# A change to a kernel

A Trainium2 kernel in Tile for eight cores. Each change is traced through the code before it is run; then its result is given, and at the end why.

## The reference

~~~python
import jax, jax.numpy as jnp
from jax import lax
import numpy as np
D_MODEL = 1024
BATCH = 1
SEQ = 1024
DEPTH = 1
CHUNK = 64
MIX_WIDTH = D_MODEL
CONV_WIDTH = MIX_WIDTH // 2
RET_WIDTH = MIX_WIDTH - CONV_WIDTH
RET_HEADS = 4
RET_HEAD_DIM = RET_WIDTH // RET_HEADS
CONV_KERNEL = 31
D_FF = 4 * D_MODEL
ROPE_BASE = 10000.0
EPS = 1e-6
IN_WIDTH = 2 * CONV_WIDTH + 4 * RET_WIDTH
kernel_name = "hybrid_conv_retention_encoder"
def rms_norm(x, g):
    xf = x.astype(jnp.float32)
    y = xf * lax.rsqrt(jnp.mean(xf * xf, axis=-1, keepdims=True) + EPS)
    return (y * g.astype(jnp.float32)).astype(x.dtype)
def layer_norm(x, g, b):
    xf = x.astype(jnp.float32)
    mu = jnp.mean(xf, axis=-1, keepdims=True)
    var = jnp.mean(jnp.square(xf - mu), axis=-1, keepdims=True)
    y = (xf - mu) * lax.rsqrt(var + EPS)
    return (y * g.astype(jnp.float32) + b.astype(jnp.float32)).astype(x.dtype)
def conv_group(u, w_dw, b_dw, ln_g, ln_b):
    a, gate = jnp.split(u, 2, axis=-1)
    h = a * jax.nn.sigmoid(gate)
    h = lax.conv_general_dilated(
        h, w_dw[:, None, :], window_strides=(1,),
        padding=[(CONV_KERNEL - 1, 0)],
        dimension_numbers=("NWC", "WIO", "NWC"),
        feature_group_count=CONV_WIDTH) + b_dw
    h = layer_norm(h, ln_g, ln_b)
    return jax.nn.silu(h)
def rotary(x, cos, sin):
    x1, x2 = jnp.split(x, 2, axis=-1)
    c = cos[None, :, None, :]
    s = sin[None, :, None, :]
    return jnp.concatenate([x1 * c - x2 * s, x1 * s + x2 * c], axis=-1)
def chunk_retention(q, k, v):
    b, s, h, d = q.shape
    n = s // CHUNK
    dt = q.dtype
    q = q.reshape(b, n, CHUNK, h, d)
    k = k.reshape(b, n, CHUNK, h, d)
    v = v.reshape(b, n, CHUNK, h, d)
    log_gamma = jnp.log(1.0 - jnp.exp2(-5.0 - jnp.arange(h, dtype=jnp.float32)))
    idx = jnp.arange(CHUNK, dtype=jnp.float32)
    dist = jnp.abs(idx[:, None] - idx[None, :])
    d_intra = jnp.exp(log_gamma[:, None, None] * dist[None]).astype(dt)
    w_key = jnp.exp(log_gamma[:, None] * (CHUNK - 1 - idx)[None]).astype(dt)
    w_qry = jnp.exp(log_gamma[:, None] * (idx + 1.0)[None]).astype(dt)
    g_chunk = jnp.exp(log_gamma * CHUNK).astype(dt)[None, :, None, None]
    scores = jnp.einsum("bnihd,bnjhd->bnhij", q, k) * d_intra
    o_intra = jnp.einsum("bnhij,bnjhe->bnihe", scores, v)
    kv = jnp.einsum("bnjhd,hj,bnjhe->nbhde", k, w_key, v)
    def step(state, kv_c):
        return state * g_chunk + kv_c, state
    _, s_prev = lax.scan(step, jnp.zeros((b, h, d, d), dt), kv)
    o_inter = jnp.einsum("bnihd,hi,nbhde->bnihe", q, w_qry, s_prev)
    return (o_intra + o_inter).reshape(b, s, h, d)
def retention_group(q, k, v, g, norm_g, cos, sin):
    b, s, _ = q.shape
    q = rotary(q.reshape(b, s, RET_HEADS, RET_HEAD_DIM), cos, sin)
    k = rotary(k.reshape(b, s, RET_HEADS, RET_HEAD_DIM), cos, sin) * (RET_HEAD_DIM ** -0.5)
    v = v.reshape(b, s, RET_HEADS, RET_HEAD_DIM)
    o = chunk_retention(q, k, v)
    o = rms_norm(o, norm_g.reshape(RET_HEADS, RET_HEAD_DIM))
    return o.reshape(b, s, RET_WIDTH) * jax.nn.silu(g)
def setup_float32(seed: int = 0) -> dict:
    key = jax.random.key(0)
    ks = jax.random.split(key, 16)
    f32 = jnp.float32
    nrm = lambda k, shape, scale: jax.random.normal(k, shape, f32) * scale
    return {
        "x": nrm(ks[0], (BATCH, SEQ, D_MODEL), 1.0),
        "norm1_g": 1.0 + nrm(ks[1], (DEPTH, D_MODEL), 0.02),
        "w_in": nrm(ks[2], (DEPTH, D_MODEL, IN_WIDTH), D_MODEL ** -0.5),
        "conv_w": nrm(ks[3], (DEPTH, CONV_KERNEL, CONV_WIDTH), CONV_KERNEL ** -0.5),
        "conv_b": nrm(ks[4], (DEPTH, CONV_WIDTH), 0.02),
        "conv_ln_g": 1.0 + nrm(ks[5], (DEPTH, CONV_WIDTH), 0.02),
        "conv_ln_b": nrm(ks[6], (DEPTH, CONV_WIDTH), 0.02),
        "ret_norm_g": 1.0 + nrm(ks[7], (DEPTH, RET_WIDTH), 0.02),
        "w_out": nrm(ks[8], (DEPTH, MIX_WIDTH, D_MODEL), MIX_WIDTH ** -0.5),
        "norm2_g": 1.0 + nrm(ks[9], (DEPTH, D_MODEL), 0.02),
        "w_ff1": nrm(ks[10], (DEPTH, D_MODEL, D_FF), D_MODEL ** -0.5),
        "w_ff2": nrm(ks[11], (DEPTH, D_FF, D_MODEL), D_FF ** -0.5),
        "final_g": 1.0 + nrm(ks[12], (D_MODEL,), 0.02),
    }
def reference_float32(x, norm1_g, w_in, conv_w, conv_b, conv_ln_g, conv_ln_b, ret_norm_g,
              w_out, norm2_g, w_ff1, w_ff2, final_g):
    s = x.shape[1]
    pos = jnp.arange(s, dtype=jnp.float32)
    inv_freq = ROPE_BASE ** (-jnp.arange(0, RET_HEAD_DIM, 2, dtype=jnp.float32) / RET_HEAD_DIM)
    ang = pos[:, None] * inv_freq[None, :]
    cos = jnp.cos(ang).astype(x.dtype)
    sin = jnp.sin(ang).astype(x.dtype)
    split_at = [2 * CONV_WIDTH + i * RET_WIDTH for i in range(4)]
    for l in range(DEPTH):
        h = rms_norm(x, norm1_g[l])
        u = h @ w_in[l]
        u_conv, q, k, v, g = jnp.split(u, split_at, axis=-1)
        a_out = conv_group(u_conv, conv_w[l], conv_b[l], conv_ln_g[l], conv_ln_b[l])
        b_out = retention_group(q, k, v, g, ret_norm_g[l], cos, sin)
        x = x + jnp.concatenate([a_out, b_out], axis=-1) @ w_out[l]
        h = rms_norm(x, norm2_g[l])
        x = x + jnp.square(jax.nn.relu(h @ w_ff1[l])) @ w_ff2[l]
    return rms_norm(x, final_g)
_first_inputs = setup_float32
def setup_float32(seed=0):
    import zlib
    import numpy as np
    out = dict(_first_inputs(seed))
    spreads = {}
    factors = {'norm1_g': 2.859,
     'conv_b': 15.958,
     'conv_ln_g': 46.488,
     'conv_ln_b': 52.475,
     'ret_norm_g': 20.415,
     'norm2_g': 10.484,
     'final_g': 8.263}
    for name, (base, spread) in spreads.items():
        noise = np.random.default_rng([zlib.crc32(name.encode()), seed]).standard_normal(out[name].shape)
        drawn = base * np.exp(spread * noise) if base else spread * noise
        out[name] = __import__('jax').numpy.asarray(drawn.astype(out[name].dtype))
    for name, factor in factors.items():
        out[name] = (out[name] * factor).astype(out[name].dtype)
    return out
_narrow_inputs = setup_float32
def setup_float32(seed=0):
    out = dict(_narrow_inputs(seed))
    wider = {'conv_ln_g': 4.18, 'conv_ln_b': 3.82, 'ret_norm_g': 3.73, 'final_g': 3.23}
    for name, times in wider.items():
        mean = out[name].mean()
        out[name] = (mean + times * (out[name] - mean)).astype(out[name].dtype)
    return out
_drawn_inputs = setup_float32
def setup_float32(seed=0):
    import zlib
    import numpy as np
    out = dict(_drawn_inputs(seed))
    spreads = {}
    factors = {}
    for name, (base, spread) in spreads.items():
        noise = np.random.default_rng([zlib.crc32(name.encode()), seed]).standard_normal(out[name].shape)
        drawn = base * np.exp(spread * noise) if base else spread * noise
        out[name] = __import__('jax').numpy.asarray(drawn.astype(out[name].dtype))
    for name, factor in factors.items():
        out[name] = (out[name] * factor).astype(out[name].dtype)
    return out
def setup_inputs():
    return {k: jnp.asarray(v).astype(jnp.bfloat16) for k, v in setup_float32(0).items()}
def reference(**inputs):
    out = reference_float32(**{k: v.astype(jnp.float32) for k, v in inputs.items()})
    return jax.tree.map(lambda v: v.astype(jnp.bfloat16), out)
~~~

## The kernel

This version passes the check below.

~~~python
import numpy as np
import ml_dtypes
import concourse.bass as bass
from concourse import mybir
from concourse.libnrt import (
    get_dma_mask_from_physical,
    logical_to_physical_core_id,
    PhysicalAddress,
)
BF = mybir.dt.bfloat16
F32 = mybir.dt.float32
ALU = mybir.AluOpType
ACTF = mybir.ActivationFunctionType
ENG = mybir.EngineType
EPS = 1e-6
S, D, H, HD = 1024, 1024, 4, 128
NT = 31
P = 128
FF_LOC = 2048
PH = ((0, 64, 2, 0), (64, 32, 4, 512), (96, 32, 4, 768))
def input_shard_spec():
    return {
        "w_ff1": (None, None, "hbm"),
        "w_ff2": (None, "hbm", None),
    }
TA = 128 + 64 + 16 + 24 + 62
TB = 512 + 512 + 256
def _block(r):
    return r ^ 1
def _tables():
    pos = np.arange(S, dtype=np.float64)
    inv = 10000.0 ** (-np.arange(0, HD, 2, dtype=np.float64) / HD)
    ang = pos[:, None] * inv[None, :]
    lg = np.log(1.0 - np.exp2(-5.0 - np.arange(H, dtype=np.float64)))
    gq = np.exp(lg[None, :] * (pos[:, None] - 512.0))
    gk = np.exp(-lg[None, :] * (pos[:, None] - 512.0)) * HD ** -0.5
    j = np.arange(P)[:, None]
    i = np.arange(P)[None, :]
    ta = np.zeros((8, P, TA))
    tb = np.zeros((8, P, TB))
    for r in range(8):
        par = r % 2
        blk = _block(r)
        blocks = (blk, blk ^ 1)
        heads = (2 * par, 2 * par + 1)
        cs, sn = [], []
        for gt in (gk, gq):
            for b in blocks:
                rows = slice(b * P, (b + 1) * P)
                for h in heads:
                    cs.append(np.cos(ang[rows]) * gt[rows, h : h + 1])
                    sn.append(np.sin(ang[rows]) * gt[rows, h : h + 1])
        dm = []
        for h in heads:
            same = (j // 64) == (i // 64)
            dm.append(np.where(i >= j, 1.0, np.where(same, np.exp(2.0 * lg[h] * (j - i)), 0.0)))
        tb[r] = np.concatenate(cs + sn + dm, axis=1)
        mask = np.zeros((P, 16))
        for q in range(4):
            mask[:, q] = float(q < r // 2)
        mask[0:32, 8] = float(blocks[0] > 0)
        mask[32:64, 8] = float(blocks[1] > 0)
        mask[:, 9] = blk % 2
        mask[:, 10] = 1 - blk % 2
        own = [2 * par, 2 * par + 1, 2 - 2 * par, 3 - 2 * par]
        order = list(range(8)) + [8 + g * 4 + o for g in range(3) for o in own]
        perm = np.zeros((P, 24))
        for c, o in enumerate(order):
            perm[o, c] = 1.0
        sel = np.zeros((P, 62))
        for a in range(2):
            for t in range(NT):
                sel[t * 4 + 2 * par + a, a * NT + t] = 0.5
        ta[r] = np.concatenate([np.eye(P), np.tile(np.eye(64), (2, 1)), mask, perm, sel], axis=1)
    f = ml_dtypes.bfloat16
    return ta.reshape(8 * P, TA).astype(f), tb.reshape(8 * P, TB).astype(f)
def _peer(arm, rank):
    base = arm.logical - arm.logical % 8
    phys = logical_to_physical_core_id(base + rank, arm.node_id_4, trn_type="TRN2")
    pa = PhysicalAddress.from_phys(phys % 128, node_id=arm.node_id_4)
    mask = get_dma_mask_from_physical(arm.pa.phys, pa.phys)
    return pa, mask
def kernel(tc, ins, outs):
    nc = tc.nc
    out = outs[0]
    V, A, G, T = nc.vector, nc.scalar, nc.gpsimd, nc.tensor
    MUL, ADD, SUB = ALU.mult, ALU.add, ALU.subtract
    groups = [list(range(8))]
    ta_np, tb_np = _tables()
    taba = nc.inline_tensor(ta_np, name="taba")
    tabb = nc.inline_tensor(tb_np, name="tabb")
    pid = nc.partition_id()
    par = pid % 2
    npar = (pid + 1) % 2
    row0 = (pid // 2) * 256 + npar * P
    prow0 = pid * P
    halo0 = (((pid // 2) * 2 + npar + 7) % 8) * P + 96
    phalo0 = ((pid + 7) % 8) * P + 96
    x = ins["x"]
    w_in = ins["w_in"][0]
    def gate(ins_, *after):
        for a in after:
            tc.add_manual_dep(
                ins_.ins,
                a.ins.name,
                mybir.DependencyInfo(mybir.DependencyClass.Sync, mybir.DependencyReason.DATA),
                reason="load after",
            )
    from contextlib import ExitStack
    with ExitStack() as es:
        es.enter_context(nc.allow_low_precision("bf16 matmul operands"))
        wp = es.enter_context(tc.tile_pool(name="wp", bufs=1))
        sp = es.enter_context(tc.tile_pool(name="sp", bufs=1))
        rp = es.enter_context(tc.tile_pool(name="rp", bufs=2))
        pm = es.enter_context(tc.tile_pool(name="pm", bufs=8, space=bass.MemoryType.PSUM))
        def bank(name):
            return pm.tile([P, 512], F32, name=name, tag="mm")
        def tbank(name):
            return pm.tile([P, 8, P], BF, name=name, tag="mm")
        def S_(shape, name, dt=BF, tag=None):
            return sp.tile(shape, dt, name=name, tag=tag or name)
        sall = S_([P, 8, 256], "sall")
        crecv = S_([P, 256], "crecv")
        rrecv = S_([P, 2, P], "rrecv")
        hpar = S_([P, 8, P], "hpar")
        fpar = S_([P, D], "fpar")
        gat = [[S_([P, 4, D // PH[j][2]], f"gat{b}{j}") for j in range(3 - (b == 0))] for b in range(2)]
        gat[0].append(nc.dram_tensor("gat02", (4, PH[2][1], D), BF, kind="Internal"))
        es.enter_context(
            tc.manual_schedule(engines={ENG.PE, ENG.Activation, ENG.DVE, ENG.SP, ENG.Pool})
        )
        ca = S_([P, TA], "ca")
        cb = S_([P, TB], "cb")
        xo = S_([P, 2, D], "xo")
        xh = S_([64, D], "xh")
        n1r = S_([8, P], "n1r")
        prow = S_([20, P], "prow")
        cbr = S_([1, 256], "cbr")
        cwr = S_([124, P], "cwr")
        wkv = wp.tile([P, 8, 2, 256], BF, name="wkv", tag="wkv")
        wq = wp.tile([P, 8, 256], BF, name="wq")
        wg = wp.tile([P, 8, 256], BF, name="wg")
        wag = wp.tile([P, 8, 2, 256], BF, name="wag", tag="wag")
        wo = wp.tile([P, 8, D], BF, name="wo")
        w1 = wp.tile([P, 8, FF_LOC], BF, name="w1")
        w2 = wp.tile([P, 16, D], BF, name="w2")
        ld = nc.sync.dma_start
        ld(out=xo[:, 1], in_=x[0, bass.ds(prow0, P), :])
        nc.scalar.dma_start(out=ca[:], in_=taba[bass.ds(pid * P, P), :])
        nc.scalar.dma_start(out=n1r[:], in_=ins["norm1_g"].rearrange("o (a c) -> (o a) c", c=P))
        ld(out=xo[:, 0], in_=x[0, bass.ds(row0, P), :])
        wkv_src = w_in[:, 1536:2560].rearrange("(k p) (t c) -> p k t c", p=P, c=512)
        for k0, k1 in ((0, 2), (2, 4), (4, 8)):
            for t in range(2):
                ld(out=wkv[:, k0:k1, t], in_=wkv_src[:, k0:k1, t, bass.ds(par * 256, 256)])
        ld(out=xh[0:32], in_=x[0, bass.ds(halo0, 32), :])
        ld(out=xh[32:64], in_=x[0, bass.ds(phalo0, 32), :])
        ld(out=wq[:], in_=w_in[:, 1024:1536].rearrange("(k p) c -> p k c", p=P)[:, :, bass.ds(par * 256, 256)])
        ld(out=cwr[:], in_=ins["conv_w"].rearrange("o t (a c) -> (o t a) c", c=P))
        ld(out=cb[:], in_=tabb[bass.ds(pid * P, P), :])
        wag_src = w_in[:, 0:1024].rearrange("(k p) (t c) -> p k t c", p=P, c=512)
        for t in (1, 0):
            ld(out=wag[:, :, t], in_=wag_src[:, :, t, bass.ds(par * 256, 256)])
        ld(out=wg[:], in_=w_in[:, 2560:3072].rearrange("(k p) c -> p k c", p=P)[:, :, bass.ds(par * 256, 256)])
        for k, (nm, n) in enumerate([("norm2_g", 8), ("conv_ln_g", 4), ("conv_ln_b", 4), ("ret_norm_g", 4)]):
            o = [0, 8, 12, 16][k]
            ld(out=prow[o : o + n, :], in_=ins[nm].rearrange("o (a c) -> (o a) c", c=P))
        ld(out=cbr[:], in_=ins["conv_b"][:, bass.ds(par * 256, 256)])
        cosT = cb[:, 0:512].rearrange("p (h c) -> p h c", c=64)
        sinT = cb[:, 512:1024].rearrange("p (h c) -> p h c", c=64)
        dm = cb[:, 1024:1280].rearrange("p (h c) -> p h c", c=P)
        ident = ca[:, 0:128]
        r64 = ca[:, 128:192]
        msk = ca[:, 192:208]
        perm = ca[0:20, 208:228]
        selw = ca[0:124, 232:294]
        zer = S_([P, 512], "zer")
        V.memset(zer[:], 0.0)
        warm = S_([P, 1], "warm", F32)
        V.memset(warm[:], 0.0)
        A.activation(warm[:], warm[:], ACTF.Silu)
        onesb = S_([P, P], "onesb")
        V.memset(onesb[:], 1.0)
        ones1 = S_([1, P], "ones1")
        V.memset(ones1[:], 1.0)
        mh = S_([P, 4], "mh", F32)
        V.memset(mh[:], -0.5)
        def rsq(dst, src, n=1):
            G.tensor_scalar(dst, src, EPS, None, ADD)
            G.tensor_tensor(dst, dst, mh[0 : dst.shape[0], 0:n], ALU.pow)
        def sumsq(junk, src, scale, acc):
            V.scalar_tensor_tensor(junk, src, scale, src, MUL, MUL, accum_out=acc)
        with tc.collective(
            replica_groups=groups,
            shared_outs=[t[:] for t in (sall, crecv, rrecv, hpar, fpar, *gat[0], *gat[1])],
            sems=14,
        ) as cc:
            s_state, s_c, s_r, s_h, *s_more = cc.sems
            s_f, s_g = s_more[0:4], s_more[4:10]
            def to_peer(*sends):
                for arm in tc.SwitchCoreId(engines=[ENG.Pool], n=128):
                    pa, mask = _peer(arm, (arm.logical % 8) ^ 1)
                    for dst, src, sem in sends:
                        cc.remote_dma(dst, src, remote_sem=sem, pid=pa.pnc, routing_id=pa.rid, dma_engine_mask=mask)
                    for dst, src, sem in sends:
                        cc.wait_inc(sem, mask.bit_count(), acquire=[dst])
            pwm = bank("pwm")
            for _ in range(6):
                T.matmul(pwm[:], zer[:, 0:P], zer[:], start=True, stop=True)
            xg = S_([P, 8, 320], "xg")
            xg4 = xg[:].rearrange("p k (b c) -> p k b c", b=2)
            ss1 = S_([P, 2], "ss1", F32)
            r1 = S_([P, 2], "r1", F32)
            junk = S_([P, D], "junk")
            g1 = S_([P, 8], "g1", F32)
            tp1 = bank("tp1")
            tx = [[tbank("tx"), tbank("tx")] for _ in range(2)]
            for b in (1, 0):
                for k in range(8):
                    T.transpose(tx[b][k // 4][:, k % 4, :], xo[:, b, k * P : (k + 1) * P], ident)
                if b == 1:
                    T.matmul(tp1[:, 0:8], n1r[:], ident[0:8, 0:8], start=True, stop=True)
                    V.tensor_copy(g1[:], tp1[:, 0:8])
                    A.activation(junk[:], xo[:, 1], ACTF.Square, scale=1.0 / 32, accum_out=ss1[:, 1:2])
                for q in range(2):
                    ks = slice(4 * q, 4 * q + 4)
                    if b and q:
                        for k in range(4, 8):
                            A.activation(xg4[:, k, b, 32:160], tx[b][1][:, k % 4, :], ACTF.Copy, scale=g1[:, k : k + 1])
                    else:
                        V.tensor_tensor(
                            xg4[:, ks, b, 32:160], tx[b][q][:, 0:4, :], g1[:, ks].unsqueeze(2).to_broadcast([P, 4, P]), MUL
                        )
            A.activation(junk[:], xo[:, 0], ACTF.Square, scale=1.0 / 32, accum_out=ss1[:, 0:1])
            rsq(r1[:], ss1[:], 2)
            mskf = S_([P, 16], "mskf", F32)
            V.tensor_copy(mskf[:], msk)
            ssh = S_([64, 1], "ssh", F32)
            A.activation(junk[0:64, :], xh[:], ACTF.Square, scale=1.0 / 32, accum_out=ssh[:])
            rh = S_([64, 1], "rh", F32)
            rsq(rh[:], ssh[:])
            G.tensor_tensor(rh[:], rh[:], mskf[0:64, 8:9], MUL)
            wT = S_([P, 2, NT], "wT")
            w64 = S_([P, 2, NT, 64], "w64")
            def w64_build(ct):
                G.tensor_tensor(
                    w64[:, ct],
                    r64.unsqueeze(1).to_broadcast([P, NT, 64]),
                    wT[:, ct].unsqueeze(2).to_broadcast([P, NT, 64]),
                    MUL,
                )
            kq = S_([P, 8, P], "kq")
            rot = S_([P, 8, P], "rot")
            tA = S_([P, 8, P], "tA")
            tB = S_([P, 8, P], "tB")
            vb = S_([P, 4, P], "vb")
            def rotary(sl):
                q4 = kq[:, sl].rearrange("p h (t c) -> p h t c", t=2)
                a4 = tA[:, sl].rearrange("p h (t c) -> p h t c", t=2)
                b4 = tB[:, sl].rearrange("p h (t c) -> p h t c", t=2)
                o4 = rot[:, sl].rearrange("p h (t c) -> p h t c", t=2)
                c3, s3 = cosT[:, sl], sinT[:, sl]
                V.tensor_tensor(a4, q4, c3.unsqueeze(2).to_broadcast([P, 4, 2, 64]), MUL)
                V.tensor_tensor(b4[:, :, 0, :], q4[:, :, 1, :], s3, MUL)
                V.tensor_tensor(b4[:, :, 1, :], q4[:, :, 0, :], s3, MUL)
                V.tensor_tensor(o4[:, :, 0, :], a4[:, :, 0, :], b4[:, :, 0, :], SUB)
                V.tensor_tensor(o4[:, :, 1, :], a4[:, :, 1, :], b4[:, :, 1, :], ADD)
            def flat(ap):
                return ap.rearrange("p a c -> p (a c)")
            pkv = [bank("pkv"), bank("pkv")]
            for k0 in (0, 4):
                for b in (1, 0):
                    for k in range(k0, k0 + 4):
                        T.matmul(
                            pkv[b][:],
                            xg[:, k, b * 160 + 32 : b * 160 + 160],
                            wkv[:, k].rearrange("p t c -> p (t c)"),
                            start=k == 0,
                            stop=k == 7,
                        )
            for b in (1, 0):
                A.activation(flat(kq[:, 2 * b : 2 * b + 2]), pkv[b][:, 0:256], ACTF.Copy, scale=r1[:, b : b + 1])
                V.tensor_scalar(flat(vb[:, 2 * b : 2 * b + 2]), pkv[b][:, 256:512], r1[:, b : b + 1], None, MUL)
            th = tbank("th")
            for k in range(8):
                T.transpose(th[:, k, 0:64], xh[:, k * P : (k + 1) * P], ident[0:64, 0:64])
            tp2 = bank("tp2")
            T.matmul(tp2[:, 0:62], cwr[:], selw, start=True, stop=True)
            V.tensor_copy(wT[:].rearrange("p a t -> p (a t)"), tp2[:, 0:62])
            w64_build(0)
            w64_build(1)
            rotary(slice(0, 4))
            V.tensor_tensor(
                xg4[:, :, :, 0:32],
                th[:, :, 0:64].rearrange("p k (b c) -> p k b c", b=2),
                g1[:].unsqueeze(2).unsqueeze(3).to_broadcast([P, 8, 2, 32]),
                MUL,
            )
            dg = S_([P, 2, 2, P], "dg")
            dgh = S_([64, 2, 64], "dgh")
            for b in range(2):
                V.tensor_scalar(dg[:, 0, b], ident, r1[:, b : b + 1], None, MUL)
                V.scalar_tensor_tensor(dg[:, 1, b], ident, r1[:, b : b + 1], dg[:, 0, b], MUL, SUB)
            V.tensor_scalar(dgh[:, 0], ident[0:64, 0:64], rh[:], None, MUL)
            V.scalar_tensor_tensor(dgh[:, 1], ident[0:64, 0:64], rh[:], dgh[:, 0], MUL, SUB)
            pq = [bank("pq0"), bank("pq1")]
            for b in range(2):
                for k in range(8):
                    T.matmul(
                        pq[b][:, 0:256], xg[:, k, b * 160 + 32 : b * 160 + 160], wq[:, k, :], start=k == 0, stop=k == 7
                    )
                A.activation(flat(kq[:, 4 + 2 * b : 6 + 2 * b]), pq[b][:, 0:256], ACTF.Copy, scale=r1[:, b : b + 1])
            pS = bank("pS")
            pT = bank("pT")
            for h in range(2):
                for b in range(2):
                    T.matmul(
                        pT[:, h * P : (h + 1) * P], rot[:, 2 * b + h, :], vb[:, 2 * b + h, :], start=b == 0, stop=b == 1
                    )
            for c in range(4):
                T.matmul(pS[:, c * P : (c + 1) * P], rot[:, c, :], vb[:, c, :], start=True, stop=True)
            st_mine = S_([P, 256], "st_mine")
            A.activation(st_mine[:], pT[:, 0:256], ACTF.Copy)
            inc_s = cc.remote_dma_broadcast_einops(
                sall[:], st_mine[:], remote_sem=s_state, repeat="R p f -> S p R f"
            )
            trig_s = cc.last_trigger
            cc.wait_inc(s_state, inc_s, acquire=[sall[:]])
            for a, base in ((2, 512), (3, 512), (0, 0), (1, 0)):
                off = (par if a % 2 == 0 else npar) * 256 + base
                d = ld(
                    out=wo[:, 2 * a : 2 * a + 2, :],
                    in_=ins["w_out"][0][bass.ds(off, 256), :].rearrange("(k p) c -> p k c", p=P),
                )
                gate(d, trig_s)
            w1s = ins["w_ff1"][0].rearrange("(k p) c -> p k c", p=P)
            w2s = ins["w_ff2"][0].rearrange("(k p) c -> p k c", p=P)
            for f in range(1):
                ld(out=w1[:, :, f * 512 : (f + 1) * 512], in_=w1s[:, :, f * 512 : (f + 1) * 512])
            mI = S_([P, 4, P], "mI")
            G.tensor_tensor(
                mI[:], ident.unsqueeze(1).to_broadcast([P, 4, P]), msk[:, 0:4].unsqueeze(2).to_broadcast([P, 4, P]), MUL
            )
            rotary(slice(4, 8))
            sS = S_([P, 512], "sS")
            A.activation(sS[:], pS[:], ACTF.Copy)
            hT = S_([P, 2, 320], "hT")
            rbc = S_([P, 320], "rbc", F32)
            def inproj(ct, half):
                ps = bank("pag")
                for k in range(8):
                    T.matmul(
                        ps[:, 0:320], wag[:, k, half, ct * P : (ct + 1) * P], xg[:, k, :], start=k == 0, stop=k == 7
                    )
                return ps
            qkT = S_([P, 8, P], "qkT")
            for ct in range(2):
                pgt = inproj(ct, 1)
                pa_ = inproj(ct, 0)
                if ct == 0:
                    pr = bank("pr")
                    pr3 = pr[:, 0:320].rearrange("p (b c) -> p b c", b=2)
                    for part in range(2):
                        T.matmul(pr3[:, :, 32:160], onesb[:], dg[:, part], start=part == 0, stop=part == 1)
                    for part in range(2):
                        T.matmul(
                            pr3[:, :, 0:32],
                            onesb[0:64, :],
                            dgh[:, part].rearrange("p (b c) -> p b c", b=2),
                            start=part == 0,
                            stop=part == 1,
                        )
                    A.activation(rbc[:], pr[:, 0:320], ACTF.Copy)
                    tqk = tbank("tqk")
                    for h in range(8):
                        T.transpose(tqk[:, h, :], rot[:, h, :], ident)
                gg = rp.tile([P, 320], BF, name="gg")
                aa = rp.tile([P, 320], BF, name="aa")
                tg = rp.tile([P, 320], BF, name="tg")
                V.tensor_tensor(gg[:], pgt[:, 0:320], rbc[:], MUL)
                A.activation(tg[:], gg[:], ACTF.Tanh, scale=0.5)
                V.tensor_tensor(aa[:], pa_[:, 0:320], rbc[:], MUL)
                V.scalar_tensor_tensor(hT[:, ct, :], tg[:], 1.0, aa[:], ADD, MUL)
                if ct == 0:
                    A.activation(flat(qkT[:]), flat(tqk[:]), ACTF.Copy)
            pst0 = bank("pst0")
            for q in range(4):
                T.matmul(
                    pst0[:, 0:256],
                    mI[:, q, :],
                    sall[:, bass.ds(par + 2 * q, 1), :].rearrange("p a c -> p (a c)"),
                    start=q == 0,
                    stop=q == 3,
                )
            psc = bank("psc")
            for c in range(4):
                T.matmul(psc[:, c * P : (c + 1) * P], qkT[:, c, :], qkT[:, 4 + c, :], start=True, stop=True)
            tpar = bank("tpar")
            T.matmul(tpar[:, 0:20], prow[:], perm, start=True, stop=True)
            st0 = S_([P, 2, 256], "st0")
            sm = S_([P, 4, P], "sm")
            V.tensor_tensor(
                sm[:].rearrange("p (b h) c -> p b (h c)", b=2),
                psc[:].rearrange("p (b h c) -> p b (h c)", b=2, c=P),
                flat(dm).unsqueeze(1).to_broadcast([P, 2, 256]),
                MUL,
            )
            for b in range(2):
                V.scalar_tensor_tensor(
                    st0[:, b], sS[:, 256 - b * 256 : 512 - b * 256], mskf[:, 9 + b : 10 + b], pst0[:, 0:256], MUL, ADD
                )
            parc = S_([P, 20], "parc", F32)
            V.tensor_copy(parc[:], tpar[:, 0:20])
            g2, lng, lnb, rg = (parc[:, a:b] for a, b in ((0, 8), (8, 12), (12, 16), (16, 20)))
            cpar = S_([P, 2, 2, 256], "cpar")
            csend = S_([P, 256], "csend")
            bst = S_([P, 3, 6], "bst", F32)
            mv = S_([P, 2], "mv", F32)
            def taps(ct):
                pcv = [bank("pcv"), bank("pcv")]
                h3 = hT[:, ct].rearrange("p (b c) -> p b c", b=2)
                for t in range(NT):
                    for i in range(2):
                        jj = t % 2
                        T.matmul(
                            pcv[i][64 * jj : 64 * jj + 64, 0:256],
                            w64[64 * i : 64 * i + 64, ct, t, :],
                            h3[64 * i : 64 * i + 64, :, 2 + t : 2 + t + P],
                            start=t < 2,
                            stop=t >= NT - 2,
                            skip_group_check=True,
                        )
                A.activation(cpar[:, ct, 0], pcv[0][:, 0:256], ACTF.Copy)
                V.tensor_copy(cpar[:, ct, 1], pcv[1][:, 0:256])
            def conv_rows(ct):
                pcs = bank("pcs")
                T.matmul(
                    pcs[:, 0:256].rearrange("p (b c) -> p b c", b=2),
                    ones1[:],
                    cbr[:, ct * P : (ct + 1) * P].unsqueeze(1).to_broadcast([1, 2, P]),
                    start=True,
                    stop=False,
                    skip_group_check=True,
                )
                for b in (1, 0):
                    for i in range(2):
                        o = b * P + i * 64
                        T.matmul(
                            pcs[:, o : o + 64],
                            cpar[:, ct, i, b * P : b * P + P],
                            r64,
                            start=False,
                            stop=True,
                            skip_group_check=True,
                        )
                A.activation(csend[:, ct * P : (ct + 1) * P], pcs[:, P : 2 * P], ACTF.Copy)
                return pcs
            taps(0)
            po = bank("po")
            for c in (2, 3, 0, 1):
                T.matmul(po[:, c * P : (c + 1) * P], sm[:, c, :], vb[:, c, :], start=True, stop=False)
                T.matmul(
                    po[:, c * P : (c + 1) * P],
                    qkT[:, 4 + c, :],
                    st0[:, c // 2, (c % 2) * P : (c % 2 + 1) * P],
                    start=False,
                    stop=True,
                )
            sso = S_([P, 4], "sso", F32)
            for c in range(4):
                pc_ = po[:, c * P : (c + 1) * P]
                A.activation(junk[:, 0:P], pc_, ACTF.Square, scale=HD ** -0.5, accum_out=sso[:, c : c + 1])
            ro = S_([P, 4], "ro", F32)
            rsq(ro[:], sso[:], 4)
            gs = S_([P, 4, P], "gs")
            yr = S_([P, 4, P], "yr")
            ty = [tbank("ty0"), tbank("ty1")]
            rsend = S_([P, 2, P], "rsend")
            rown = S_([P, 2, P], "rown")
            def grows(b, pg, k0, k1):
                for k in range(k0, k1):
                    T.matmul(
                        pg[:, 0:256], xg[:, k, b * 160 + 32 : b * 160 + 160], wg[:, k, :], start=k == 0, stop=k == 7
                    )
            def gated(b, pg):
                A.activation(flat(gs[:, 2 * b : 2 * b + 2]), pg[:, 0:256], ACTF.Silu, scale=r1[:, b : b + 1])
                for c in (2 * b, 2 * b + 1):
                    V.scalar_tensor_tensor(
                        yr[:, c, :], po[:, c * P : (c + 1) * P], ro[:, c : c + 1], gs[:, c, :], MUL, MUL
                    )
            def ret_turn(b):
                for h in range(2):
                    T.transpose(ty[b][:, h, :], yr[:, 2 * b + h, :], ident)
            def ret_cols(b, dst):
                if b == 1:
                    V.tensor_tensor(dst[:], ty[b][:, 0:2, :], rg[:, 0:2].unsqueeze(2).to_broadcast([P, 2, P]), MUL)
                else:
                    for h in range(2):
                        A.activation(dst[:, h, :], ty[b][:, h, :], ACTF.Copy, scale=rg[:, h : h + 1])
            pg1 = bank("pg1")
            grows(1, pg1, 0, 8)
            gated(1, pg1)
            taps(1)
            pcs0 = conv_rows(0)
            ret_turn(1)
            ret_cols(1, rsend)
            V.bn_stats(bst[:, 0], pcs0[:, 0:P])
            pcs1 = conv_rows(1)
            V.bn_stats(bst[:, 1], pcs1[:, 0:P])
            to_peer((rrecv[:], rsend[:], s_r), (crecv[:], csend[:], s_c))
            pg0 = [bank("pg0"), bank("pg0")]
            for h in range(2):
                for k in range(8):
                    T.matmul(
                        pg0[h][:, 0:P], xg[:, k, 32:160], wg[:, k, h * P : (h + 1) * P], start=k == 0, stop=k == 7
                    )
            bn_i = V.bn_stats(bst[:, 2], crecv[:])
            for f in range(1, 3):
                d = ld(out=w1[:, :, f * 512 : (f + 1) * 512], in_=w1s[:, :, f * 512 : (f + 1) * 512])
                gate(d, bn_i)
            V.bn_aggr(mv[:], bst[:].rearrange("p a c -> p (a c)"))
            lrs = S_([P, 1], "lrs", F32)
            V.tensor_scalar(lrs[:], mv[:, 1:2], EPS, None, ADD)
            G.tensor_tensor(lrs[:], lrs[:], mh[:, 0:1], ALU.pow)
            for h in range(2):
                A.activation(gs[:, h, :], pg0[h][:, 0:P], ACTF.Silu, scale=r1[:, 0:1])
            for c in range(2):
                V.scalar_tensor_tensor(yr[:, c, :], po[:, c * P : (c + 1) * P], ro[:, c : c + 1], gs[:, c, :], MUL, MUL)
            pw = [bank("pw0"), bank("pw1")]
            def wout(n, src, kk, start=False, stop=False):
                for a in range(len(kk)):
                    for c in range(4):
                        T.matmul(
                            pw[n][:, c * P : (c + 1) * P],
                            wo[:, kk[a], (4 * n + c) * P : (4 * n + c + 1) * P],
                            src[:, a, :],
                            start=start and a + c == 0,
                            stop=stop and a == len(kk) - 1,
                            skip_group_check=True,
                        )
            def residual(n, start=False):
                for c in range(4):
                    T.matmul(
                        pw[n][:, c * P : (c + 1) * P],
                        xo[:, 0, (4 * n + c) * P : (4 * n + c + 1) * P],
                        ident,
                        start=start and c == 0,
                        stop=False,
                        skip_group_check=True,
                    )
            residual(0, start=True)
            wout(0, rrecv, (6, 7))
            wout(1, rrecv, (6, 7), start=True)
            residual(1)
            ret_turn(0)
            ret_cols(0, rown)
            zc = S_([P, 4, P], "zc")
            V.tensor_scalar(zc[:, 0, :], pcs0[:, 0:P], mv[:, 0:1], lrs[:], SUB, MUL)
            V.tensor_scalar(zc[:, 1, :], pcs1[:, 0:P], mv[:, 0:1], lrs[:], SUB, MUL)
            V.tensor_scalar(flat(zc[:, 2:4]), crecv[:], mv[:, 0:1], lrs[:], SUB, MUL)
            tz = [tbank("tz0"), tbank("tz1")]
            yTc = S_([P, 4, P], "yTc")
            wout(0, rown, (4, 5))
            for ct in range(4):
                T.transpose(tz[ct // 2][:, ct % 2, :], zc[:, ct, :], ident)
            for ct in range(4):
                A.activation(
                    yTc[:, ct, :], tz[ct // 2][:, ct % 2, :], ACTF.Silu, scale=lng[:, ct : ct + 1], bias=lnb[:, ct : ct + 1]
                )
            wout(1, rown, (4, 5))
            for n, a in ((0, 0), (0, 1), (1, 0), (0, 2), (0, 3), (1, 1), (1, 2), (1, 3)):
                wout(n, yTc[:, a : a + 1], (a,), stop=a == 3)
            hT2 = S_([P, 8, P], "hT2")
            x2T = S_([P, 8, P], "x2T", tag="tA")
            x2 = S_([P, D], "x2")
            def gain2(n, c0, c1):
                V.tensor_tensor(
                    hT2[:, 4 * n + c0 : 4 * n + c1, :],
                    pw[n][:, c0 * P : c1 * P].rearrange("p (c r) -> p c r", r=P),
                    g2[:, 4 * n + c0 : 4 * n + c1].unsqueeze(2).to_broadcast([P, c1 - c0, P]),
                    MUL,
                )
            gain2(0, 0, 4)
            gain2(1, 0, 2)
            for c in (2, 3):
                A.activation(hT2[:, 4 + c, :], pw[1][:, c * P : (c + 1) * P], ACTF.Copy, scale=g2[:, 4 + c : 5 + c])
            to_peer((hpar[:], hT2[:], s_h))
            A.activation(flat(x2T[:, 0:4]), pw[0][:], ACTF.Copy)
            x2_i = V.tensor_copy(flat(x2T[:, 4:8]), pw[1][:])
            d = ld(out=w1[:, :, 1536:2048], in_=w1s[:, :, 1536:2048])
            gate(d, x2_i)
            for f in range(4):
                d = ld(out=w2[:, 4 * f : 4 * f + 4], in_=w2s[:, 4 * f : 4 * f + 4])
                gate(d, x2_i)
            fg = S_([P, 768], "fg")
            for g, c0, c1, n in ((2, 0, 512, 64), (4, 512, 768, 32)):
                for h in range(g):
                    ld(
                        out=fg[n * h : n * h + n, c0:c1],
                        in_=ins["final_g"][h * (c1 - c0) : (h + 1) * (c1 - c0)].unsqueeze(0).to_broadcast([n, c1 - c0]),
                    )
            cmb = S_([P, 4, 32], "cmb", F32)
            G.tensor_tensor(
                cmb[:],
                r64[:, 0:32].unsqueeze(1).to_broadcast([P, 4, 32]),
                r64[:, 32:64].unsqueeze(1).to_broadcast([P, 4, 32]),
                ADD,
            )
            epst = S_([P, 1], "epst", F32)
            G.memset(epst[:], EPS)
            ss2 = S_([P, 3], "ss2", F32)
            sw2 = S_([P, 1], "sw2", F32)
            r2 = S_([P, 3], "r2", F32)
            def swap(dst, src, n=64):
                for p0 in range(0, P, n):
                    p1 = p0 ^ n
                    V.tensor_copy(dst[p0 : p0 + n], src[p1 : p1 + n])
            hid = wp.tile([P, 2, 16, P], BF, name="hid", tag="wkv")
            src = (hT2, hpar)
            def ff1(b, q, parts=1):
                pf = bank("pf")
                n = 8 // parts
                for k0 in range(0, 8, n):
                    for f in range(4 * q, 4 * q + 4):
                        for k in range(k0, k0 + n):
                            T.matmul(
                                pf[:, (f % 4) * P : (f % 4 + 1) * P],
                                w1[:, k, f * P : (f + 1) * P],
                                src[b][:, k, :],
                                start=k == 0 and (parts == 1 or f % 4 == 0),
                                stop=k == 7,
                                skip_group_check=parts > 1,
                            )
                rl = rp.tile([P, 512], BF, name="rl")
                A.activation(rl[:], pf[:], ACTF.Relu)
                V.tensor_tensor(
                    hid[:, bass.ds((npar, par)[b], 1), 4 * q : 4 * q + 4, :].rearrange("p b f c -> p (b f c)"),
                    rl[:],
                    rl[:],
                    MUL,
                )
            ff1(0, 0, 2)
            ff1(0, 1)
            tx2 = [tbank("tx2"), tbank("tx2")]
            for j, (row0, n, g, off) in enumerate(PH):
                kn = 8 // g
                k0 = 2 * (j // 2)
                for k in range(kn):
                    for h in range(g):
                        T.transpose(
                            tx2[min(j, 1)][n * h : n * h + n, k0 + k, :], x2T[:, kn * h + k, row0 : row0 + n], ident
                        )
            for i in range(2):
                V.tensor_copy(x2[:, 512 * i : 512 * i + 512], flat(tx2[i][:, 0:4]))
            for j, (row0, n, g, off) in enumerate(PH):
                A.activation(
                    junk[:, 0 : D // g], x2[:, off : off + D // g], ACTF.Square, scale=1.0 / 32, accum_out=ss2[:, j : j + 1]
                )
            for b, q in ((1, 0), (1, 1), (0, 2), (1, 2), (0, 3), (1, 3)):
                ff1(b, q)
            CH = (
                (((0, 512),), ((0, 256),), ((0, 256),)),
                (((0, 512),), ((0, 256),), ((0, 160), (160, 96))),
            )
            A.activation(warm[:], warm[:], ACTF.Sqrt)
            pcb = bank("pcb")
            cmb_ = cmb[:].rearrange("p a c -> p (a c)")
            T.matmul(pcb[:, 4:6], cmb_, ss2[:, 1:3], start=True, stop=True)
            swap(sw2, ss2[:, 0:1])
            V.scalar_tensor_tensor(r2[:, 0:1], ss2[:, 0:1], EPS, sw2[:], ADD, ADD)
            V.tensor_scalar(r2[:, 1:3], pcb[:, 4:6], EPS, None, ADD)
            V.reciprocal(r2[:], r2[:])
            pps = [[[], [], []], [[], [], []]]
            for b, j in ((0, 0), (1, 0), (0, 1), (0, 2), (1, 1), (1, 2)):
                row0, n, g, off = PH[j]
                for n0, nn in CH[b][j]:
                    pp = bank("pp")
                    for f in range(16):
                        for h in range(g):
                            c0 = D // g * h + n0
                            T.matmul(
                                pp[n * h : n * h + n, 0:nn],
                                hid[:, b, f, row0 : row0 + n],
                                w2[:, f, c0 : c0 + nn],
                                start=f == 0,
                                stop=f == 15,
                                skip_group_check=True,
                            )
                    pps[b][j].append(pp)
            yp = wp.tile([P, D], F32, name="yp", tag="wag")
            fs = [S_([P, D // PH[j][2]], f"fs{j}", tag=("mI", "tB", "qkT")[j]) for j in range(3)]
            fin = [S_([P, D // PH[j][2]], f"fin{j}", tag=("zer", "sm", "kq")[j]) for j in range(3)]
            rsb = [S_([P, 8], f"rsb{j}", F32) for j in range(3)]
            def arrivals(arm, b):
                base = arm.logical - arm.logical % 8
                tot = 0
                for o in range(8):
                    if _block(o) % 2 != b:
                        continue
                    srcp = logical_to_physical_core_id(base + o, arm.node_id_4, trn_type="TRN2")
                    tot += get_dma_mask_from_physical(srcp % 128, arm.pa.phys).bit_count()
                return tot
            for arm in tc.SwitchCoreId(engines=[ENG.PE, ENG.Pool, ENG.DVE, ENG.Activation, ENG.SP], n=128):
                r = arm.logical % 8
                own = _block(r) % 2
                peer_pa, peer_mask = _peer(arm, r ^ 1)
                first_pa, first_mask = _peer(arm, 0)
                def chunk(b, j, c):
                    n0, nn = CH[b][j][c]
                    return slice(PH[j][3] + n0, PH[j][3] + n0 + nn), nn
                def send_sums(b, j, c=0):
                    n0, nn = CH[b][j][c]
                    ns, _ = chunk(b, j, c)
                    i_ = A.activation(fs[j][:, n0 : n0 + nn], pps[b][j][c][:, 0:nn], ACTF.Copy)
                    cc.remote_dma(
                        fpar[:, ns],
                        fs[j][:, n0 : n0 + nn],
                        remote_sem=s_f[j + c],
                        pid=peer_pa.pnc,
                        routing_id=peer_pa.rid,
                        dma_engine_mask=peer_mask,
                    )
                    return i_
                def arrived(b):
                    for j in range(3):
                        for c in range(len(CH[b][j])):
                            ns, nn = chunk(b, j, c)
                            cc.wait_inc(s_f[j + c], peer_mask.bit_count(), acquire=[fpar[:, ns]])
                def psum_part(b, j, c=0):
                    ns, nn = chunk(b, j, c)
                    V.scalar_tensor_tensor(yp[:, ns], pps[b][j][c][:, 0:nn], r2[:, j : j + 1], x2[:, ns], MUL, ADD)
                def total(b, j, c=0):
                    ns, nn = chunk(b, j, c)
                    V.scalar_tensor_tensor(yp[:, ns], fpar[:, ns], r2[:, j : j + 1], yp[:, ns], MUL, ADD)
                    acc = rsb[j][:, c : c + 1]
                    if c == 0:
                        A.activation(junk[:, ns], yp[:, ns], ACTF.Square, scale=1.0 / 32, accum_out=acc)
                    else:
                        V.scalar_tensor_tensor(junk[:, ns], yp[:, ns], 1.0 / D, yp[:, ns], MUL, MUL, accum_out=acc)
                def inv_rms(b, j):
                    t = rsb[j]
                    if PH[j][2] == 2 or b == 0:
                        swap(t[:, 3:4], t[:, 0:1])
                        V.scalar_tensor_tensor(t[:, 4:5], t[:, 0:1], EPS * 2 / PH[j][2], t[:, 3:4], ADD, ADD)
                        if PH[j][2] == 2:
                            A.activation(t[:, 6:7], t[:, 4:5], ACTF.Sqrt)
                        else:
                            swap(t[:, 5:6], t[:, 4:5], 32)
                            A.activation(t[:, 6:7], t[:, 4:5], ACTF.Sqrt, bias=t[:, 5:6])
                    else:
                        nc_ = len(CH[b][j])
                        for c in range(nc_):
                            T.matmul(
                                pcb[:, j : j + 1],
                                cmb_,
                                t[:, c : c + 1],
                                start=c == 0,
                                stop=c == nc_ - 1,
                            )
                        A.activation(t[:, 6:7], pcb[:, j : j + 1], ACTF.Sqrt, bias=epst[:])
                def finish(b, j):
                    o, w = PH[j][3], D // PH[j][2]
                    f0 = min(o, 512)
                    rs = rsb[j][:, 7:8]
                    V.reciprocal(rs, rsb[j][:, 6:7])
                    V.scalar_tensor_tensor(fin[j][:], yp[:, o : o + w], rs, fg[:, f0 : f0 + w], MUL, MUL)
                    cc.remote_dma(
                        gat[0][2][r // 2].rearrange("r (g c) -> g r c", g=PH[j][2])
                        if (b, j) == (0, 2)
                        else gat[b][j][:, r // 2, :],
                        fin[j][:],
                        remote_sem=s_g[3 * b + j],
                        pid=first_pa.pnc,
                        routing_id=first_pa.rid,
                        dma_engine_mask=first_mask,
                    )
                def store(b, j, pool=0):
                    row0, n, g, off = PH[j]
                    cc.wait_inc(s_g[3 * b + j], arrivals(arm, b), acquire=[gat[b][j][:]])
                    if (b, j) == (0, 2):
                        dst = out[0].rearrange("(q t r) c -> t q r c", t=2, r=P)
                        nc.sync.dma_start(out=dst[b, :, row0 : row0 + n], in_=gat[b][j][:])
                        return
                    dst = out[0].rearrange("(q t r) (g c) -> t g r q c", t=2, r=P, g=g)
                    for h in range(g):
                        eng = nc.gpsimd if h >= g - pool else nc.sync
                        eng.dma_start(out=dst[b, h][row0 : row0 + n], in_=gat[b][j][n * h : n * h + n])
                if own == 0:
                    arrived(0)
                    psum_part(0, 0)
                    total(0, 0)
                    inv_rms(0, 0)
                    finish(0, 0)
                    send_sums(1, 0)
                    psum_part(0, 1)
                    total(0, 1)
                    inv_rms(0, 1)
                    finish(0, 1)
                    psum_part(0, 2)
                    send_sums(1, 1)
                    total(0, 2)
                    send_sums(1, 2, 0)
                    send_sums(1, 2, 1)
                    inv_rms(0, 2)
                    finish(0, 2)
                else:
                    arrived(1)
                    send_sums(0, 0)
                    psum_part(1, 0)
                    send_sums(0, 1)
                    total(1, 0)
                    inv_rms(1, 0)
                    finish(1, 0)
                    send_sums(0, 2)
                    psum_part(1, 1)
                    total(1, 1)
                    psum_part(1, 2, 0)
                    total(1, 2, 0)
                    inv_rms(1, 1)
                    psum_part(1, 2, 1)
                    total(1, 2, 1)
                    inv_rms(1, 2)
                    finish(1, 1)
                    finish(1, 2)
                    if r == 0:
                        store(0, 0)
                        store(1, 0)
                        store(0, 1)
                        store(0, 2)
                        store(1, 1, 1)
                        store(1, 2, 2)
~~~

## The check

Each version is built for the chip and then run in the instruction-level simulator with its race detector on. The run must end, and the outputs must be finite and agree with the reference within bounds. A version can fail by a data race, a semaphore race, a deadlock, NaN or inf, wrong values, a read of memory that it has not written, or a refusal by the build. The simulator fills memory that was never written with NaN and refuses most reads of bytes that still belong to an earlier tile. Tile gives a tile its slot at its first write; tiles of one tag take their slots in the order in which the code first writes them, while other ready work may be reordered; a deadlock over slots is found when the kernel is built. The race detector takes semaphore waits and drains, with what follows from them, as order. Queue order serves between TensorE's matmuls and transposes, except in the row-tile case below; on another engine it does not order a compute instruction's write after an earlier compute instruction's read, whatever the distance. It also counts as data races, when nothing orders them, two engines on one PSUM bank and 32-partition quadrant, reads included; two matmuls from different row tiles of one tiling mode into one bank and quadrant; and two Pool instructions in which different Q7 cores both read or both write the same 16 partitions, the cores being counted from each operand's start partition. A wait on an engine's compute instruction covers its earlier compute instructions. Most reads of SBUF or PSUM bytes last written under another tensor's name are refused, padding included.

## Change 1, to the kernel above

~~~diff
--- before.py
+++ after.py
@@ -120,7 +120,7 @@
         def S_(shape, name, dt=BF, tag=None):
             return sp.tile(shape, dt, name=name, tag=tag or name)
         sall = S_([P, 8, 256], "sall")
-        crecv = S_([P, 256], "crecv")
+        crecv = S_([P, 304], "crecv")
         rrecv = S_([P, 2, P], "rrecv")
         hpar = S_([P, 8, P], "hpar")
         fpar = S_([P, D], "fpar")
@@ -192,7 +192,7 @@
             V.scalar_tensor_tensor(junk, src, scale, src, MUL, MUL, accum_out=acc)
         with tc.collective(
             replica_groups=groups,
-            shared_outs=[t[:] for t in (sall, crecv, rrecv, hpar, fpar, *gat[0], *gat[1])],
+            shared_outs=[t[:] for t in (sall, rrecv, hpar, fpar, *gat[0], *gat[1])] + [crecv[:, 0:280]],
             sems=14,
         ) as cc:
             s_state, s_c, s_r, s_h, *s_more = cc.sems
@@ -413,8 +413,9 @@
             V.tensor_copy(parc[:], tpar[:, 0:20])
             g2, lng, lnb, rg = (parc[:, a:b] for a, b in ((0, 8), (8, 12), (12, 16), (16, 20)))
             cpar = S_([P, 2, 2, 256], "cpar")
-            csend = S_([P, 256], "csend")
-            bst = S_([P, 3, 6], "bst", F32)
+            csend = S_([P, 280], "csend")
+            def stats(t, c0, ct):
+                return t[:, c0 + 12 * ct : c0 + 12 * ct + 12].bitcast(F32)
             mv = S_([P, 2], "mv", F32)
             def taps(ct):
                 pcv = [bank("pcv"), bank("pcv")]
@@ -504,21 +505,22 @@
             pcs0 = conv_rows(0)
             ret_turn(1)
             ret_cols(1, rsend)
-            V.bn_stats(bst[:, 0], pcs0[:, 0:P])
+            V.bn_stats(stats(csend, 256, 0), pcs0[:, P : 2 * P])
             pcs1 = conv_rows(1)
-            V.bn_stats(bst[:, 1], pcs1[:, 0:P])
-            to_peer((rrecv[:], rsend[:], s_r), (crecv[:], csend[:], s_c))
+            V.bn_stats(stats(csend, 256, 1), pcs1[:, P : 2 * P])
+            to_peer((rrecv[:], rsend[:], s_r), (crecv[:, 0:280], csend[:], s_c))
+            V.bn_stats(stats(crecv, 280, 0), pcs0[:, 0:P])
+            V.bn_stats(stats(crecv, 280, 1), pcs1[:, 0:P])
             pg0 = [bank("pg0"), bank("pg0")]
             for h in range(2):
                 for k in range(8):
                     T.matmul(
                         pg0[h][:, 0:P], xg[:, k, 32:160], wg[:, k, h * P : (h + 1) * P], start=k == 0, stop=k == 7
                     )
-            bn_i = V.bn_stats(bst[:, 2], crecv[:])
+            bn_i = V.bn_aggr(mv[:], crecv[:, 256:304].bitcast(F32))
             for f in range(1, 3):
                 d = ld(out=w1[:, :, f * 512 : (f + 1) * 512], in_=w1s[:, :, f * 512 : (f + 1) * 512])
                 gate(d, bn_i)
-            V.bn_aggr(mv[:], bst[:].rearrange("p a c -> p (a c)"))
             lrs = S_([P, 1], "lrs", F32)
             V.tensor_scalar(lrs[:], mv[:, 1:2], EPS, None, ADD)
             G.tensor_tensor(lrs[:], lrs[:], mh[:, 0:1], ALU.pow)
@@ -551,18 +553,19 @@
             residual(0, start=True)
             wout(0, rrecv, (6, 7))
             wout(1, rrecv, (6, 7), start=True)
+            ret_turn(0)
             residual(1)
-            ret_turn(0)
             ret_cols(0, rown)
             zc = S_([P, 4, P], "zc")
             V.tensor_scalar(zc[:, 0, :], pcs0[:, 0:P], mv[:, 0:1], lrs[:], SUB, MUL)
             V.tensor_scalar(zc[:, 1, :], pcs1[:, 0:P], mv[:, 0:1], lrs[:], SUB, MUL)
-            V.tensor_scalar(flat(zc[:, 2:4]), crecv[:], mv[:, 0:1], lrs[:], SUB, MUL)
+            V.tensor_scalar(flat(zc[:, 2:4]), crecv[:, 0:256], mv[:, 0:1], lrs[:], SUB, MUL)
             tz = [tbank("tz0"), tbank("tz1")]
             yTc = S_([P, 4, P], "yTc")
-            wout(0, rown, (4, 5))
             for ct in range(4):
                 T.transpose(tz[ct // 2][:, ct % 2, :], zc[:, ct, :], ident)
+                if ct == 1:
+                    wout(0, rown, (4, 5))
             for ct in range(4):
                 A.activation(
                     yTc[:, ct, :], tz[ct // 2][:, ct % 2, :], ACTF.Silu, scale=lng[:, ct : ct + 1], bias=lnb[:, ct : ct + 1]
~~~

### Trace

1. The diff, hunk by hunk.
 - `crecv` grows from 256 to 304 bf16 columns (512 to 608 bytes per partition).
 - `shared_outs` now lists `crecv[:, 0:280]` in place of the whole tile.
 - `csend` grows to 280 columns, `bst` goes, and `stats(t, c0, ct)` gives a 12-column bf16 slice seen as 6 fp32.
 - Two `bn_stats` write into `csend`, two into `crecv`; the send carries 280 columns; `bn_aggr` reads 24 fp32 and becomes `bn_i`.
 - `ret_turn(0)` moves ahead of `residual(1)`.
 - `zc` reads `crecv[:, 0:256]`.
 - `wout(0, rown, (4, 5))` moves between the `tz0` and `tz1` transposes.

2. Indices and alignment. `stats(csend, 256, 0)` is columns 256:268, bytes 512:536; `ct` 1 is 268:280, bytes 536:560. `stats(crecv, 280, 0)` is bytes 560:584 and `ct` 1 is 584:608, exactly the row end. Every start is a multiple of 4, and the rows of 560 and 608 bytes divide by 4, so the fp32 views have whole partition steps (140 and 152 words). The Trainium skill's SBUF rule asks for a start at a multiple of the element size; that is met.

3. Do the statistics describe the right rows? A core works on its own block at `b` = 0 and on its peer's at `b` = 1. Columns P:2P of `pcs0` and `pcs1` are what `csend` copies for the peer. The new `bn_stats(..., pcs0[:, P : 2 * P])` therefore measures the 128 channels that the peer lacks, for the peer's rows. On arrival, `crecv[:, 256:280]` holds two groups from the peer and 280:304 two from `pcs0[:, 0:P]` and `pcs1[:, 0:P]`. Formerly the groups had 128, 128 and 256 elements; now four of 128, total 512 either way. `bn_aggr` gets 48/2 = 24 fp32, four records of six, where 18 made three. The peer's part is now taken before bf16 rounding, which moves the mean and variance negligibly.

4. Is every byte of `crecv[:, 256:304]` written before the read? 256:280 comes by `(crecv[:, 0:280], csend[:], s_c)` and `wait_inc(..., acquire=[dst])` covers that destination. 280:304 comes from the two local `bn_stats` on the Vector engine, and Tile tracks them as writes of the same tile. In the source, `csend` is written at 0:128 and 128:256 by `conv_rows` and 256:280 by the statistics, all before `to_peer`. No column of the 280 is unwritten, and no other tensor name enters.

5. Could the peer's write collide with the local statistics? Remote bytes end at 560 and local ones begin at 560. There is no shared byte, whichever comes first. Taking 280:304 out of `shared_outs` also leaves those columns local. At 560 bytes a transfer is above the 512 that the skill names for line rate; it does not say what a descriptor's tail does to neighbouring bytes.

6. PSUM neighbours. ScalarE copies `pcs0[:, P:2P]` while VectorE measures the same bank and quadrants. Overlap of the two reads would count as a collision. Both go through the one tile `pcs0`, and Tile serializes accesses of two engines to one bank within a tensor; the earlier code had this pair too, on different columns. `pcs1` is another tile, hence another bank, so its matmuls do not meet the reads of `pcs0`. The added local pair stays on VectorE.

7. Semaphores. `s_c` still gets one remote DMA per core and one `wait_inc` of `mask.bit_count()`. The size changes but neither the DMA count nor the mask does. `s_r` is untouched.

8. Waits gone with `bst`, and the gate. `bn_i` was the `bn_stats` that read `crecv`; it is now `bn_aggr`, which reads arrived columns too, so `w1` loads 1 and 2 still follow the arrival. Can a cycle form? Pool's send needs `csend`, made by ScalarE and by VectorE instructions that precede any wait for the peer. The two `crecv` writes come after the send in code; even if they waited on arrival, the peer's send would not depend on them. Each core thus sends before it needs to receive.

9. Moved TensorE work and slots. First writes in tag `mm` run `pcs0`, `ty1`, `pcs1`, two `pg0`, `pw0`, `pw1`, `ty0`, `tz0`, `tz1`: the same order as before. Before `ty0`, the live tiles are `po`, `pcs0`, `pcs1`, two `pg0`, `pw0`, `pw1`: seven, and `ty1` has had its last read in `ret_cols(1, rsend)`, so an eighth slot is there. `tz0` and `tz1` can use slots of `po` and `pg0`, whose last readers are the `gs` and `yr` lines ahead. `ret_turn(0)` needs `yr`, hence `bn_aggr` ahead of it on VectorE; nothing there needs `residual(1)`. `tz0` needs `zc`, which needs `mv` and `lrs`, not `wout(0, rown)`. That `wout` needs `ret_cols(0, rown)`, issued earlier on ScalarE. No cycle.

10. Accumulation bits. `pw[0]` starts in `residual(0, start=True)`, `pw[1]` in `wout(1, rrecv, ..., start=True)`; both precede the moved lines. The transposes clear bits of the banks of `ty0` and `tz0` only, and two live tiles never share a bank. The sums in `pw` commute.

11. Raw fp32 bits inside a bf16 DMA. The low half of a mean or a variance sum can look like a bf16 NaN: eight exponent bits all ones come about once in 256. Does arithmetic see that view? The DMA is bf16 to bf16, without cast, so it moves bytes; `bn_aggr` reads fp32, and `zc` reads only 0:256. Whether the simulator tests copied elements for NaN under their bf16 dtype is not on the printed lines.

12. Space. `crecv` adds 96 bytes and `csend` 48, less 72 for `bst`: negligible beside about 190 KiB of roughly 208. No line uses `bst` any longer.

13. Weighing. No order, coverage or value fault was found. The riskiest new access is the `bn_aggr` read of `crecv[:, 256:304]`, half remote and half local; `acquire=[dst]` over 0:280 and the two `stats(crecv, 280, ...)` writes close it. The remaining doubt is a NaN-looking half-word in the send. The forecast is a pass.

Verdict before the run: it passes the check (chance of passing: 77 in 100).

### Result

The version produced NaN or inf.

~~~text
concourse.bass_interp.WorkerFailure: Worker process crashed during simulation: 1 (exit code 1), 2 (exit code 1), 3 (exit code 1), 4 (exit code 1), 5 (exit code 1), 6 (exit code 1), 7 (exit code 1), 8 (exit code 1)
Worker 1 raised bass_rust.NonfiniteError: csend_425 has 3 nan elements, 0.008370535714285714%
(The other workers' errors are in this exception's `raised`, and on stderr.)
~~~

## Trying a fix

Step 11's doubt is the fault: `csend_425` has 3 NaN among 128 x 280 = 35840 bf16 elements, 0.00837%, likely low halves of statistics at columns 256:280. The send needs a 4-byte view, whose exponents come from finite fp32 records or finite upper bf16 halves; one line supplies it.

~~~diff
--- before.py
+++ after.py
@@ -509,5 +509,5 @@
             pcs1 = conv_rows(1)
             V.bn_stats(stats(csend, 256, 1), pcs1[:, P : 2 * P])
-            to_peer((rrecv[:], rsend[:], s_r), (crecv[:, 0:280], csend[:], s_c))
+            to_peer((rrecv[:], rsend[:], s_r), (crecv[:, 0:280].bitcast(F32), csend[:].bitcast(F32), s_c))
             V.bn_stats(stats(crecv, 280, 0), pcs0[:, 0:P])
             V.bn_stats(stats(crecv, 280, 1), pcs1[:, 0:P])
~~~

Both sides become 140 fp32 words over the same 560 bytes, so the statistics are tested at their own width and each bf16 pair is finite when its upper value is. Counts, masks, bytes and total space stay as they were. The new risk is that the remote send or `acquire=[dst]` does not accept a view of another dtype than the shared tile, or that the test goes by the tile's dtype. That risk looks moderate. Chance of passing: 80 in 100.

The patched version passed the check.

The run confirms that `csend` and `crecv`, still bf16 tiles, pass when the send views them as F32, and that the send and `acquire=[dst]` take such views. The same 560 bytes travel, so the patch only quiets the check; the patched version was not run on a chip. It adds no order and gives up no part of the change. The message does not place the three elements, but the passing run does: `zc` reads columns 0:256 as bf16 and `bn_aggr` reads the records as fp32, so a NaN in those columns, or a NaN or inf fp32 record, would have failed the run, yet it passed. They are therefore low halves of finite statistics words at 256:280.

## Why change 1 failed

The rule that decides is the dtype under which an access reads the bytes. `csend[:]` presents fp32 words as bf16 pairs, and the low element is the word's bottom 16 mantissa bits. It is a bf16 NaN when its eight exponent bits are all ones and its seven fraction bits are not zero. The rule comes from the message and the run: with the tile's declaration unchanged, the F32 view of the send passes, so the send, not the tile's dtype, decided the case.

Before the change `bst` was an `F32` tile that stayed on the core, and `csend` held nothing but bf16 rows.

Only the simulator's check objects. A chip would move the same bytes, since the copy has no cast, and `bn_aggr` reads them as fp32.

The trace in hindsight. Step 11 gave the rate of NaN patterns, about one in 256, but never multiplied it. The 24 statistics columns hold 12 words on 128 partitions, 1536 low halves per core; random bits would give about six hits, so a hit on each core was to be expected. The check lists NaN as a failure by itself, and the printed send read `csend[:]` as bf16. Step 13 demoted this to "the remaining doubt" and forecast a pass.

Step 4 asked only whether every column is written, not what the written bits mean under the dtype in which the send reads them. Step 8 says that `csend` is made by VectorE instructions "that precede any wait for the peer". That is false: the `st0` lines ahead of them on VectorE read `pst0`, whose matmuls read `sall`, and that read waits for the broadcasts of all the cores. Each core issues its own broadcast before that read, so no cycle forms and the step's conclusion stands. Of the deciding steps, 2 and 5 hold, and the patched version keeps their byte ranges.

To carry over. When fp32 results are packed into a bf16 tile through a bitcast, check what their low halves read as in each later access, a DMA included, and multiply the NaN rate by the number of words. A simulator that tests the elements in the dtype of the access reports them, though the bytes are sound; moving them under a 4-byte view avoids it.
